# A change to a kernel

A Trainium2 kernel in raw Bass. Each change is traced through the code before it is run; then its result is given, and at the end why.

## The inputs

From the reference program:

~~~python
D_MODEL = 1024
BATCH = 1
SEQ = 256
DEPTH = 2
N_EVEN = (DEPTH + 1) // 2
N_ODD = DEPTH // 2
HEAD_DIM = 64
ATT_HEADS = D_MODEL // (2 * HEAD_DIM)
ATT_WIDTH = ATT_HEADS * HEAD_DIM
ROPE_DIM = HEAD_DIM // 4
ROPE_THETA = 500000.0
DILATED_BRANCHES = ((128, 1), (512, 4), (2048, 16))
ATT_BLOCK = 128
NEG_INF = -1e30
SSM_WIDTH = D_MODEL - ATT_WIDTH
SSM_GROUP = 16
SSM_GROUPS = SSM_WIDTH // SSM_GROUP
SSM_STATE = 64
EVEN_IN = 3 * ATT_WIDTH + SSM_WIDTH
LRU_WIDTH = D_MODEL
LRU_BLOCKS = 4
LRU_BLOCK_DIM = LRU_WIDTH // LRU_BLOCKS
CONV_WIDTH = 4
RG_C = 8.0
FFN_HIDDEN = -(-8 * D_MODEL // (3 * 256)) * 256
NORM_EPS = 1e-6
GRID_W = 64
ROPE_THETA_2 = 10000.0
Q_BLOCK = 128
EPS = 1e-6
N_MIXERS = 2
N_MEM = 256
MEM_HEADS = 4
MEM_HEAD_DIM = 128
MEM_W = MEM_HEADS * MEM_HEAD_DIM
MLA_HEADS = 8
MLA_Q_RANK = 384
MLA_KV_RANK = 256
MLA_NOPE = 128
MLA_ROPE = 64
MLA_V = 128
MLA_IN_W = MLA_Q_RANK + MLA_KV_RANK + MLA_ROPE
GQA_HEADS = 8
GQA_KV_HEADS = 2
GQA_HEAD_DIM = 128
def setup_inputs(seed=0):
    out = dict(first_inputs(seed))
    for name, value in second_inputs(seed + 1).items():
        if name != "x":
            out[name + "_2"] = value
    return out
def setup_inputs(seed=0):
    import zlib
    import numpy as np
    out = dict(_drawn_inputs(seed))
    spreads = {}
    factors = {'s5_a_re': 8.0,
     'rg_conv_b': 2.902,
     'rg_b_r': 8.0,
     'rg_b_i': 8.0,
     'mem_norm_2': 8.0,
     'norm_mix_2': 6.133,
     'memq_norm_2': 8.0,
     'memk_norm_2': 8.0,
     'mla_q_a_norm_2': 8.0,
     'mla_kv_a_norm_2': 8.0,
     'mla_q_norm_2': 8.0,
     'mla_k_norm_2': 8.0,
     'gqa_q_norm_2': 8.0,
     'gqa_k_norm_2': 8.0}
    for name, (base, spread) in spreads.items():
        noise = np.random.default_rng([zlib.crc32(name.encode()), seed]).standard_normal(out[name].shape)
        drawn = base * np.exp(spread * noise) if base else spread * noise
        out[name] = __import__('jax').numpy.asarray(drawn.astype(out[name].dtype))
    for name, factor in factors.items():
        out[name] = (out[name] * factor).astype(out[name].dtype)
    return out
~~~

## The kernel

This version passes the check below. Parts that the changes do not touch are left out, as marked.

~~~python
import numpy as np
import concourse.bass as bass
from concourse import mybir
from collections import namedtuple
from contextlib import ExitStack
F = 2816
# ... lines 7 to 12 stand in the diff
    return [[cut(name, lead, k, 2, [(0, 1024)])] for k in range(0, nkt, 2)]
def nat(name, lead, cols, nkt=8, per=4):
    return [[cut(name, lead, k, per, cols)] for k in range(0, nkt, per)]
# ... lines 16 to 21 left out
def plan():
    p = {}
    order = []
    def add(key, chunks):
        p[key] = list(range(len(order), len(order) + len(chunks)))
        order.extend(chunks)
# ... lines 28 to 34 stand in the diff
        if g > 1:
            add(f"rg{g - 2}", [[("rg", 2 * g - 4), ("rg", 2 * g - 3)]])
# ... lines 37 to 94 left out
        elif name in ("s5_a_re", "s5_a_im"):
# ... lines 96 to 100 left out
    return np.ascontiguousarray(np.concatenate(parts, axis=1))
def s5_layout(inputs):
    out = []
    for name in ("s5_b_re", "s5_b_im"):
        b = inputs[name][0].reshape(4, 4, 2, 64, 16)
        w = np.zeros((4, 4, 2, 16, 2, 64), np.float32)
# ... lines 107 to 115 stand in the diff
    col = np.tile(np.arange(64, dtype=np.float32), 4)
    ax = dim // 2
    inv = (np.float32(10000.0) ** (-np.arange(0, ax, 2, dtype=np.float32) / np.float32(ax))).astype(np.float32)
    cs, sn = [], []
    for pos in (row, col):
        ang = (pos[:, None] * inv).astype(np.float32)
# ... lines 122 to 125 left out
def tables():
# ... lines 127 to 131 left out
    two = lambda a: a.reshape(2, 128, 256).transpose(1, 0, 2).reshape(128, 512)
# ... lines 133 to 146 left out
class Tally:
    def __init__(self):
        self.n = 0
    def up(self):
# ... lines 151 to 160 stand in the diff
Signals = namedtuple("Signals", SIGNALS)
# ... lines 162 to 171 left out
def program(nc, A, PLAN, NCH):
    f32, f32r, i32 = mybir.dt.float32, mybir.dt.float32r, mybir.dt.int32
    ALU, ACT, AX = mybir.AluOpType, mybir.ActivationFunctionType, mybir.AxisListType
    MUL, ADD, SUB = ALU.mult, ALU.add, ALU.subtract
    TWO_PI = 6.283185307179586
    MAGIC = 12582912.0
# ... lines 178 to 181 left out
    with top:
        S = Signals(*[top.enter_context(nc.semaphore("s_" + n)) for n in SIGNALS.split()])
        scope = [top]
        def sb(name, shape, dt=f32):
            return scope[-1].enter_context(nc.sbuf_tensor(name, shape, dt))
        X = sb("X", [128, 2, 1024])
        HTh, HTl = sb("HTh", [128, 8, 256], f32r), sb("HTl", [128, 8, 256], f32r)
        YAh, YAl = sb("YAh", [128, 12, 256], f32r), sb("YAl", [128, 12, 256], f32r)
        RAW = sb("RAW", [128, NR, CH])
        WH, WL = sb("WH", [128, NW, CH], f32r), sb("WL", [128, NW, CH], f32r)
        BC = sb("BC", [128, 1024])
# ... lines 193 to 196 left out
        YG = sb("YG", [128, 2, 1024])
        JK = sb("JK", [128, 1024])
        PS = top.enter_context(nc.psum_tensor("PS", [128, 8, 512], f32))
        def col(name, i=0, n=1):
            return cst[:, COL[name] + i:COL[name] + i + n]
        def pair(b):
            return PS[:, b, :].rearrange("p (a c) -> p a c", a=2)
        def quad(a):
            return a[:, :, :].rearrange("p a (b k) -> p a b k", b=2)
# ... lines 206 to 213 left out
        with ExitStack() as sc:
            scope.append(sc)
            cbias = sb("cbias", [128, 2, 256])
            tt = sb("tt", [128, 256])
            inv = sb("inv", [128, 8])
            uT = sb("uT", [128, 4, 256])
            Qn, Kn, Vn = sb("Qn", [128, 2, 512]), sb("Kn", [128, 2, 512]), sb("Vn", [128, 2, 512])
# ... lines 221 to 245 stand in the diff
        with ExitStack() as sc:
            scope.append(sc)
# ... lines 248 to 257 left out
        with ExitStack() as sc:
# ... lines 259 to 266 left out
            RP, RQ = (BC[:, 512 * i:512 * i + 512].rearrange("p (h d) -> p h d", d=64) for i in range(2))
# ... lines 268 to 284 left out
            scope.pop()
# ... lines 286 to 292 stand in the diff
        FPAIRS = ((0, 1), (6, 7), (2, 3))
        def ydst(f, k):
            return (YAh, YAl, k) if k < 12 else (FB[f][0], FB[f][1], k - 12)
# ... lines 296 to 315 left out
        def pe(e):
            def mm3(out, ah, al, bh, bl, start, stop):
                e.matmul(out, ah, bh, start=start, stop=False)
                e.matmul(out, ah, bl, start=False, stop=False)
                return e.matmul(out, al, bh, start=False, stop=stop)
            def transp(out, src):
                p = src.shape[0]
                return e.transpose(out, src, ident[0:p, 0:p])
# ... lines 324 to 327 left out
            def four(b, src, jp, before=None):
                for j in range(2):
                    for t in range(2):
                        if before:
                            before(j, t)
                        o = j * 256 + t * 128
                        tk = transp(PS[:, b, o:o + 128], src[:, t, 128 * (2 * jp + j):128 * (2 * jp + j) + 128])
                return tk
            def turn(ed, t):
                for j in range(2):
                    if ed:
                        e.wait_ge(S.x, x_n(ed, t, j))
                    for i in range(4):
                        k = 4 * j + i
                        tk = transp(PS[:, 4 + 2 * t + j, 128 * i:128 * i + 128], X[:, t, 128 * k:128 * k + 128])
                    tk.then_inc(S.turn, 1)
# ... lines 344 to 408 left out
            def ffn(f, ed, free1=None):
# ... lines 410 to 422 left out
                for g in range(1, 11):
                    def freed(k, t):
                        if k == 0 and g > 2:
                            e.wait_ge(S.an, gt_n(f, g - 3, t))
# ... lines 427 to 470 stand in the diff
                        e.wait_ge(S.pairs, 6)
# ... lines 472 to 499 left out
                    tk.then_inc(S.pv, 1)
                def finish(g):
                    if g == 0:
                        e.wait_ge(S.pta, 5)
                    four(2, Y0, 0, lambda j, t: e.wait_ge(S.yt, 2 * g + t + 1) if j == 0 else None).then_inc(S.ytp, 1)
                for h in range(10):
                    if h < 8:
                        products(h)
                    step(h)
# ... lines 509 to 578 left out
            e.wait_ge(S.c_x0, 16)
            turn(0, 0)
            edge_mm(PLAN["ev_u"], 4, 512, (0, 1), 0, lambda: e.wait_ge(S.c_x1, 16))
# ... lines 582 to 594 stand in the diff
                if t == 0:
                    e.wait_ge(S.ev, 5 + jp)
                e.wait_ge(S.rope, 1)
# ... lines 598 to 611 left out
            def v_free(k, t):
                if k == 0:
                    e.wait_ge(S.ev, 3 + t)
            rows_mm(PLAN["ev_q"], 4, 8, 512, HT, (2, 3), hook=behind_q)
# ... lines 616 to 640 stand in the diff
                    if g == 3:
                        e.wait_ge(S.mlo, 2 + 2 * jp)
                    elif g:
# ... lines 644 to 816 left out
        def act(e):
# ... lines 818 to 820 left out
            def feed(c):
                while n_split[0] <= min(c + NW, NCH - 1):
                    n = n_split[0]
                    e.wait_ge((S.w0, S.w1, S.w2)[n % NR], 16 * (n // NR + 1))
                    if n >= NW:
                        e.wait_ge(S.used, n - NW + 1)
                    split_hi(n)
                    n_split[0] = n + 1
            def copy(out, src, scale=1.0):
                return e.activation(out, src, ACT.Copy, scale=scale)
            GAINS = (("norm_mix_pre", 0), ("norm_ffn_pre", 0), ("norm_mix_pre", 8), ("norm_ffn_pre", 8),
                     ("norm_mix_2", 0), ("norm_ffn_2", 0), ("norm_mix_2", 8), ("norm_ffn_2", 8))
            def turn(ed, t):
                name, gi = GAINS[ed]
                ts = slice(128 * t, 128 * t + 128)
                for j in range(2):
                    e.wait_ge(S.turn, turn_n(ed, t, j))
                    for i in range(4):
                        k = 4 * j + i
                        tk = copy(HTh[:, k, ts], PS[:, 4 + 2 * t + j, 128 * i:128 * i + 128], col(name, gi + k))
                    tk.then_inc(S.hthi, 1)
# ... lines 842 to 854 left out
            def edge_mm(cs, ed):
                turn(ed, 1)
                feed(cs[0] - 1)
                row_squares(ed)
                feed(cs[0])
# ... lines 860 to 965 left out
            e.wait_ge(S.c_x1, 16)
            edge_mm(PLAN["ev_u"], 0)
            e.wait_ge(S.used, PLAN["ev_u"][1] + 1)
# ... lines 969 to 1017 stand in the diff
                    copy(dst[:, 2 * jp:2 * jp + 2, :], pair(banks[jp]), scale).then_inc(S.pairs, 1)
# ... lines 1019 to 1024 stand in the diff
                    seg_a(0)
# ... lines 1026 to 1031 stand in the diff
                if ci == 0:
                    pairs(1, QT, (0, 1), 0.125)
                    seg_b(1)
# ... lines 1035 to 1043 left out
            def attn_out(n, b, i0):
                e.wait_ge(S.ytp, n)
                copy(YAh[:, i0:i0 + 2, :], pair(b)).then_inc(S.oh, 1)
            def attention0():
# ... lines 1048 to 1058 stand in the diff
                        for t in range(2):
                            n = 128 * (t + 1)
# ... lines 1061 to 1065 left out
                    if 0 <= h - 1 < 8:
                        dst, src = PT0[:, (h - 1) % 2, :, :].rearrange("p t k -> p (t k)"), PS[:, 2 + (h - 1) % 2, :]
                        e.wait_ge(S.tp, h)
                        if h - 1 > 1:
                            e.wait_ge(S.pv, h - 2)
                        copy(dst[:, 0:256], src[:, 0:256])
                        copy(dst[:, 384:512], src[:, 384:512]).then_inc(S.pta, 1)
# ... lines 1073 to 1085 stand in the diff
                for t in range(2):
                    copy(ZN[:, g % 2, t, :], PS[:, pr[t], :], st[:, 2 + t:3 + t]).then_inc(S.zo, 1)
# ... lines 1088 to 1324 left out
        def dve(e):
# ... lines 1326 to 1329 left out
            def feed(c):
                while n_split[0] <= min(c + NW, NCH - 1):
                    n = n_split[0]
                    e.wait_ge(S.hi, n + 4)
                    split_lo(n)
                    n_split[0] = n + 1
            def rest(out, src, hi, gain=None):
                if gain is None:
                    return e.tensor_tensor(out, src, hi.bitcast(f32), SUB)
                return e.scalar_tensor_tensor(out, src, gain, hi.bitcast(f32), MUL, SUB)
            GAINS = (("norm_mix_pre", 0), ("norm_ffn_pre", 0), ("norm_mix_pre", 8), ("norm_ffn_pre", 8),
                     ("norm_mix_2", 0), ("norm_ffn_2", 0), ("norm_mix_2", 8), ("norm_ffn_2", 8))
            def turn(ed, t):
                name, gi = GAINS[ed]
                ts = slice(128 * t, 128 * t + 128)
                for j in range(2):
                    e.wait_ge(S.hthi, turn_n(ed, t, j))
                    for i in range(4):
                        k = 4 * j + i
                        rest(HTl[:, k, ts], PS[:, 4 + 2 * t + j, 128 * i:128 * i + 128], HTh[:, k, ts], col(name, gi + k)).then_inc(S.htlo, 1)
            def variance(name, out, ss, n):
                e.tensor_scalar(out, ss, 1.0 / n, 1e-6, MUL, ADD).then_inc(S.var, 1)
            def row_var(ed):
                e.wait_ge(S.rowsq, 2 * ed + 2)
                variance(f"row{ed}", st[:, 2:4], st[:, 2:4], 1024)
# ... lines 1355 to 1371 left out
            def edge_mm(cs, ed):
                turn(ed, 1)
                feed(cs[0] - 1)
                row_var(ed)
                feed(cs[0])
# ... lines 1377 to 1381 left out
            def wide_mm(cs, ed, behind=None, after=()):
                for ci, c in enumerate(cs[:-2]):
                    if ci == 0 and behind:
                        behind()
# ... lines 1386 to 1395 stand in the diff
                if ed < 8:
                    turn(ed, 0)
                e.wait_ge(S.used, cs[-1] + 1)
                add(ed, 1)
            def ffn(f, ed):
# ... lines 1401 to 1412 left out
                def fold(g):
                    hi, lo, j = ydst(f, 2 * g)
# ... lines 1415 to 1477 left out
            e.wait_ge(S.pa, PA["N1"])
            e.tensor_scalar(N1, N1, -1.0, TWO_PI / 4, MUL, ADD).then_inc(S.pd, pd.up())
            AR, AI = col("s5_a_re", 0, 16), col("s5_a_im", 0, 16)
# ... lines 1481 to 1489 stand in the diff
            e.tensor_tensor(DEN, N1, N2, ADD).then_inc(S.pd, pd.up())
            e.wait_ge(S.pd, PD["DEN"])
# ... lines 1492 to 1499 left out
            e.tensor_tensor(N2, CS, AI, MUL).then_inc(S.pd, pd.up())
            e.wait_ge(S.pd, PD["u"])
            e.tensor_tensor(FI, N1, N2, SUB).then_inc(S.pd, pd.up())
# ... lines 1503 to 1584 stand in the diff
                else:
                    seg_a(0)
# ... lines 1587 to 1599 left out
            def attn_lo(n, b, i0):
                e.wait_ge(S.oh, n)
                rest(YAl[:, i0:i0 + 2, :], pair(b), YAh[:, i0:i0 + 2, :]).then_inc(S.ol, 1)
            def divide(G, hs, Y, den, banks, at, wd, dv_, last_ex, last_pv, turned):
# ... lines 1604 to 1609 left out
                for t in range(2):
                    e.tensor_tensor(Y[:, t, :].rearrange("p (h d) -> p h d", d=dv_),
                                    PS[:, banks[t], at[t]:at[t] + wd].rearrange("p (h d) -> p h d", d=dv_),
                                    den[:, t, hs].unsqueeze(2).to_broadcast([128, 4, dv_]), MUL).then_inc(S.yt, 1)
            def attention0():
# ... lines 1615 to 1625 stand in the diff
                    if h < 8:
                        for t in range(2):
# ... lines 1628 to 1632 left out
                            e.tensor_tensor_reduce(out=SM0[:, h % 2, t, 0:n], in0=PS[:, h % 2, 256 * t:256 * t + n], in1=cbias[:, t, 0:n],
                                                   scale=-1.0, scalar=3e38, op0=ADD, op1=ALU.min, accum_out=M0[:, h, t:t + 1]).then_inc(S.mx, 1)
                    if h == 5 or h == 9:
                        g = h // 8
# ... lines 1637 to 1651 stand in the diff
                if g == 0:
# ... lines 1653 to 1890 left out
        def pool(e):
# ... lines 1892 to 1897 left out
            def mem_rows():
                for t in range(2):
                    e.dma_start(MN[:, t, :], A["mem"][128 * t:128 * t + 128, :]).then_inc(S.c_mem, 16)
# ... lines 1901 to 1907 stand in the diff
            for n, Z in enumerate((Qn, Kn)):
                for t in range(2):
# ... lines 1910 to 1921 left out
                    e.wait_ge(S.ropes, ropes.n)
                    tk = e.tensor_tensor(zv[:, :, 8:16], RA[:, :, 8:16], RB[:, :, 0:8], ADD)
                    if t:
# ... lines 1925 to 1930 stand in the diff
            power("row1", 2, 2)
# ... lines 1932 to 1970 left out
        def sync(e):
# ... lines 1972 to 1979 left out
            e.dma_start(inv[:, :], A["tab"][:, 896:904]).then_inc(S.c_i, 16)
            weights(0)
            e.dma_start(X[:, 1, :], A["x"][128:256, :]).then_inc(S.c_x1, 16)
# ... lines 1983 to 1992 stand in the diff
                e.wait_ge(S.x, x_n(8, t, 0))
                e.dma_start(A["out"][128 * t:128 * t + 128, 0:512], X[:, t, 0:512]).then_inc(S.c_o0, 16)
            e.wait_ge(S.c_o0, 32)
# ... lines 1996 to 2011 left out
def kernel(**inputs):
# ... lines 2013 to 2015 left out
    PLAN, order = plan()
    tab, tab2 = tables()
    rows = np.concatenate([a["norm_mix_post"][0], a["norm_mix_post"][1], a["norm_ffn_post"][0], a["norm_ffn_post"][1],
# ... lines 2019 to 2031 left out
    A = {n: nc.dram_tensor("in_" + n, v.shape, mybir.dt.from_np(v.dtype), kind="ExternalInput").ap() for n, v in arrays.items()}
# ... lines 2033 to 2036 left out
~~~

## The check

Each version is built for the chip and then run in the instruction-level simulator with its race detector on. The run must end, and the outputs must be finite and agree with the reference within bounds. A version can fail by a data race, a semaphore race, a deadlock, NaN or inf, wrong values, a read of memory that it has not written, or a refusal by the build. The simulator fills memory that was never written with NaN and refuses most reads of bytes that still belong to an earlier tile. The race detector takes semaphore waits and drains, with what follows from them, as order. Queue order serves between TensorE's matmuls and transposes, except in the row-tile case below; on another engine it does not order a compute instruction's write after an earlier compute instruction's read, whatever the distance. It also counts as data races, when nothing orders them, two engines on one PSUM bank and 32-partition quadrant, reads included; two matmuls from different row tiles of one tiling mode into one bank and quadrant; and two Pool instructions in which different Q7 cores both read or both write the same 16 partitions, the cores being counted from each operand's start partition. A wait on an engine's compute instruction covers its earlier compute instructions. Most reads of SBUF or PSUM bytes last written under another tensor's name are refused, padding included.

## Change 1, to the kernel above

~~~diff
--- before.py
+++ after.py
@@ -7,6 +7,7 @@
 CH = 2048
 NR = 3
 NW = 3
+EV_OUT = (4, 6, 0, 2)
 def cut(name, lead, k0, nk, cols):
     return ("mat", name, lead, k0, nk, tuple(cols))
 def wide(name, lead, nkt):
@@ -28,7 +29,7 @@
     for key, c in (("u", 1536), ("q", 0), ("k", 512), ("v", 1024)):
         add("ev_" + key, nat("ev_w_in", 0, [(c, 512)]))
     add("glu", nat("s5_w_glu", 0, [(0, 512)], 4))
-    add("ev_out", wide("ev_w_out", 0, 8))
+    add("ev_out", [[cut("ev_w_out", 0, k, 2, [(0, 1024)])] for k in EV_OUT])
     add("ffn0", ffn_chunks("ffn_w_gate", "ffn_w_up", 0, "ffn_w_down", 0))
     for g in range(4):
         add(f"od{g}", nat("od_w_in", 0, [(512 * g, 512)]))
@@ -107,9 +108,14 @@
         for g in range(2):
             w[:, :, g, :, g, :] = b[:, :, g].transpose(0, 1, 3, 2)
         out.append(w.transpose(1, 2, 3, 0, 4, 5).reshape(128, 512))
-    for name in ("s5_c_re", "s5_c_im"):
-        c = inputs[name][0].reshape(16, 2, 16, 64)
-        out.append(c.transpose(1, 3, 0, 2).reshape(128, 256))
+    for name in ("s5_b_re", "s5_b_im", "s5_c_re", "s5_c_im"):
+        m = inputs[name][0]
+        m = m if "_b_" in name else m.transpose(0, 2, 1)
+        m = m.reshape(16, 2, 64, 16)
+        w = np.zeros((2, 64, 16, 2, 16), np.float32)
+        for g in range(2):
+            w[g, :, :, g, :] = m[:, g].transpose(1, 0, 2)
+        out.append(w.reshape(128, 512))
     return np.ascontiguousarray(np.concatenate(out, axis=1))
 def rope_tables(dim):
     row = np.repeat(np.arange(4, dtype=np.float32), 64)
@@ -151,10 +157,10 @@
         self.n += 1
         return 1
 SIGNALS = """w0 w1 w2 hi lo used
-    c_c c_id c_x0 c_x1 c_p c_i c_t c_B c_C c_m c_b0 c_bc c_tb c_gr c_mem c_o0 c_o1
+    c_c c_id c_x0 c_x1 c_p c_i c_t c_B c_C c_m c_S c_bc c_tb c_gr c_mem c_o0 c_o1
     fills half turn hthi htlo x yg sq ssum var rs rowsq hsq
     rsx th sg an fold yhi ylo
-    pa pd dv ev pairs uq rope ropes bu ang sab trig nr bread cp ch w ssm gy gh gl
+    pa pd dv ev pairs uq rope ropes bhalf bu ang sab trig nr bread bet bbe k0p k0 ch w ssm gy gh gl
     qk mx ex tp pta ptd pv yt ytp oh ol glua glud
     lama lamd zo zt xg conv cph cpl gt tg odth odaa b4 b1 b2 b3 b8 b9 b10
     mt mhi mlo msq qpr kz vm z nz gturn gout ct cth ctl gq kv kpp kpt qpp qpt"""
@@ -221,25 +227,29 @@
             QT, KT = sb("QT", [128, 4, 256]), sb("KT", [128, 4, 256])
             yq = sb("yq", [128, 4, 256])
             BB = sb("BB", [128, 2, 4, 128])
-            CC = sb("CC", [128, 2, 16, 16])
+            BBe = sb("BBe", [128, 2, 4, 128])
+            CFo, CFe = sb("CFo", [128, 2, 16, 32]), sb("CFe", [128, 2, 16, 32])
+            K0 = sb("K0", [128, 4, 32])
             pos = sb("pos", [128, 2], i32)
             s5 = sb("s5", [128, 16, 16])
             DT, R, THE, PH, SN, CS, N1, N2, DEN, FR, FI = (s5[:, i, :] for i in range(11))
+            ARE, R2 = s5[:, 11, :], s5[:, 12, :]
             ang, angn = sb("ang", [128, 2, 8]), sb("angn", [128, 2, 8])
             rc, rsn = sb("rc", [128, 2, 2, 8]), sb("rsn", [128, 2, 2, 8])
             posf = sb("posf", [128, 2])
-            CP = sb("CP", [128, 3, 4, 128])
-            CF = sb("CF", [128, 3, 16, 16])
-            CT_ = sb("CT", [128, 16, 16])
-            cosT, sinT = sb("cosT", [128, 4, 256]), sb("sinT", [128, 4, 256])
-            T2, TN = (JK[:, 512 * i:512 * i + 512].rearrange("p (a b) -> p a b", a=2) for i in range(2))
-            W = [sb(f"W{i}", [128, 2, 256]) for i in range(4)]
+            cosT, sinT = sb("cosT", [128, 8, 128]), sb("sinT", [128, 8, 128])
+            T2, TN = (JK[:, 512 * i:512 * i + 512].rearrange("p (a b) -> p a b", a=4) for i in range(2))
+            W = [sb(f"W{i}", [128, 4, 128]) for i in range(4)]
+            CT_, CU_ = (W[i][:, :, :].rearrange("p a (b c) -> p (a b) c", c=32) for i in range(2))
+            BS = BC[:, :].rearrange("p (r j c) -> p r j c", r=2, j=16)
+            CC, AB = (YG[:, i, :].rearrange("p (r j c) -> p r j c", r=2, j=16) for i in range(2))
             hp = sb("hp", [128, 1])
-            T0, T1 = (YG[:, i, :].rearrange("p (a b) -> p a b", a=4) for i in range(2))
+            G0, G1 = (YG[:, i, :].rearrange("p (a b) -> p a b", a=8) for i in range(2))
+            T0 = YG[:, 0, :].rearrange("p (a b) -> p a b", a=4)
             RA, RB = sb("RA", [128, 8, 16]), sb("RBb", [128, 8, 16])
             PT0 = sb("A0PT", [128, 2, 2, 256])
             M0, den0 = sb("A0M", [128, 8, 2]), sb("A0den", [128, 2, 8])
-            P0, SM0, Y0 = quad(Kn), quad(Qn), CC[:, :, :, :].rearrange("p r j c -> p r (j c)")
+            P0, SM0, Y0 = quad(Kn), quad(Qn), YG[:, 1, 0:512].rearrange("p (t k) -> p t k", t=2)
             scope.pop()
         FB[0] = ffn_buffers("ffn0")
         KM, VM = sb("KM", [128, 2, 4, 256]), sb("VM", [128, 2, 2, 512])
@@ -286,7 +296,7 @@
         FB[3] = ffn_buffers("ffn3")
         L = lambda i: lm[:, i, :]
         PD = numbered("R TH a1 a2 a3 a4 a5 THE PH posf g0 g1 b1 b2 b3 b4 b5 ANG ANGN N1 SN CS CSm AA AB DEN REC p q s FR r u v FI "
-                      "f1 f2 f3 f4 f5 f6 CF")
+                      "h1 h2 h3 h4 h5 AB_ R2 f1 f2 f3 f4 f5 f6 e1 e2 e3 e4 e5 CF")
         PA = numbered("DT angn N1 rope SN CS")
         FFNS = ("ffn0", "ffn1", "ffn2", "ffn3")
         WHEN = (3, 5, 5, 5, 5, 3, 3, 3)
@@ -427,44 +437,80 @@
                     rows_mm(cs[2 * g:2 * g + 2], 4, 8, 512, (HTh, HTl), FPAIRS[g % 3], freed)
                     fold(g - 1)
                 wide_mm(cs[22:], ed + 1, lambda k: ydst(f, k), lambda ci: e.wait_ge(S.ylo, fold_n(f, ci)), lambda: fold(10))
-            def b_u(k):
-                if k:
-                    e.wait_ge(S.bread, k)
-                for jj in (2 * (k % 2), 2 * (k % 2) + 1):
+            def b_turn():
+                e.wait_ge(S.pd, PD["AB_"])
+                for ri in range(2):
+                    for q in range(4):
+                        tk = transp(PS[:, 6 + ri, 128 * q:128 * q + 128], AB[:, ri, 4 * q:4 * q + 4, :].rearrange("p j c -> p (j c)"))
+                tk.then_inc(S.bet, 1)
+            def direct_terms():
+                e.wait_ge(S.pd, PD["CF"])
+                e.wait_ge(S.bbe, 2)
+                for q in range(4):
                     for ri in range(2):
-                        tk = e.matmul(PS[:, 4 + jj % 2, 256 * ri:256 * ri + 256], BB[32 * jj:32 * jj + 32, ri, k // 2, :],
-                                      uT[32 * jj:32 * jj + 32, k // 2, :], start=True, stop=True)
-                tk.then_inc(S.bu, 1)
-            def c_h(k):
-                e.wait_ge(S.cp, k // 2 + 1)
-                e.wait_ge(S.w, 4 * k + 4)
-                if k % 2 == 0 and k:
-                    e.wait_ge(S.ssm, k // 2)
-                for jj in (2 * (k % 2), 2 * (k % 2) + 1):
-                    for i in range(4):
-                        tk = e.matmul(PS[:, 7, 0:256], CP[:, (0, 1, 2, 2)[i], jj, :], W[i][:, jj % 2, :],
-                                      start=jj == 0 and i == 0, stop=jj == 3 and i == 3)
+                        for j in range(4):
+                            tk = e.matmul(PS[32 * j:32 * j + 32, 6, 32 * q:32 * q + 32], BS[:, ri, 4 * q + j, :], CFo[:, ri, 4 * q + j, :],
+                                          start=q == 0 and ri == 0, stop=q == 3 and ri == 1)
+                tk.then_inc(S.k0p, 1)
+            def b_u(q):
+                if q:
+                    e.wait_ge(S.bread, q)
+                for half in range(2):
+                    if half:
+                        e.wait_ge(S.bhalf, q + 1)
+                    for par, B in enumerate((BBe, BB)):
+                        for ri in range(2):
+                            for j in (2 * half, 2 * half + 1):
+                                rows, o = slice(32 * j, 32 * j + 32), 256 * half + 128 * ri
+                                tk = e.matmul(PS[:, 4 + j % 2, o:o + 128], B[rows, ri, q, :], uT[rows, q, par:256:2],
+                                              start=half == 0 and par == 0 and ri == 0, stop=half == 1 and par == 1 and ri == 1)
+                    tk.then_inc(S.bu if half else S.bhalf, 1)
+            def c_h(q):
+                if q == 0:
+                    e.wait_ge(S.k0, 1)
+                else:
+                    e.wait_ge(S.ssm, q)
+                e.wait_ge(S.w, 4 * q + 4)
+                for j in range(4):
+                    rows = slice(32 * j, 32 * j + 32)
+                    e.matmul(PS[rows, 7, 0:128], K0[rows, q, :], uT[rows, q, 0:256:2], start=True, stop=False)
+                for i in range(4):
+                    for j in range(4):
+                        e.matmul(PS[32 * j:32 * j + 32, 7, 128:256], CFo[:, i // 2, 4 * q + j, :], W[i][:, j, :], start=False, stop=False)
+                    for j in range(4):
+                        tk = e.matmul(PS[32 * j:32 * j + 32, 7, 1:128], CFe[:, i // 2, 4 * q + j, :], W[i][:, j, 0:127], start=False, stop=i == 3)
                 tk.then_inc(S.ch, 1)
-            def seg_a(k):
-                if k == 0:
+            def seg_a(q):
+                if q == 0:
                     b_u(0)
                 else:
-                    c_h(k - 1)
-            def seg_b(k):
-                if k < 7:
-                    b_u(k + 1)
+                    c_h(q - 1)
+            def seg_b(q):
+                if q < 3:
+                    b_u(q + 1)
             def pairs(src, banks, ready):
                 for jp in range(2):
                     four(banks[jp], src, jp, lambda j, t: ready(jp, t) if j == 0 else None).then_inc(S.uq, 1)
+            def glu():
+                c = PLAN["glu"][0]
+                e.wait_ge(S.lo, c + 4)
+                e.wait_ge(S.gl, 1)
+                for k in range(4):
+                    for m in range(4):
+                        w = slice(512 * k + 128 * m, 512 * k + 128 * m + 128)
+                        tk = mm3(PS[:, 4 + m // 2, 256 * (m % 2):256 * (m % 2) + 256], WH[:, c % NW, w], WL[:, c % NW, w],
+                                 YAh[:, 8 + k, :], YAl[:, 8 + k, :], k == 0 and m % 2 == 0, k == 3 and m % 2 == 1)
+                tk.then_inc(S.used, 1)
             def attention0():
                 def step(h):
                     if h == 0:
                         seg_b(2)
+                    elif h == 1:
                         seg_a(3)
-                    elif h % 2:
-                        seg_b((h + 5) // 2)
-                    else:
-                        seg_a((h + 6) // 2)
+                    elif h == 3:
+                        c_h(3)
+                    elif h == 6:
+                        glu()
                 def products(h):
                     b, pr = h % 2, slice(64 * (h % 2), 64 * (h % 2) + 64)
                     if h == 0:
@@ -582,13 +628,16 @@
             def behind_q(ci):
                 if ci == 0:
                     pairs(Qn, (4, 5), lambda jp, t: e.wait_ge(S.ev, t + 1) if jp == 0 else None)
+                    b_turn()
                 else:
                     e.wait_ge(S.c_B, 16)
                     e.wait_ge(S.pairs, 2)
+                    e.wait_ge(S.bbe, 2)
                     seg_a(0)
             def behind_k(ci):
                 if ci == 0:
                     seg_b(0)
+                    direct_terms()
                 else:
                     seg_a(1)
             def q_ready(jp, t):
@@ -616,25 +665,12 @@
             rows_mm(PLAN["ev_k"], 4, 8, 512, HT, (0, 1), k_free, behind_k)
             rows_mm(PLAN["ev_v"], 4, 8, 512, HT, (2, 3), v_free, behind_v)
             attention0()
-            c_h(7)
-            c = PLAN["glu"][0]
-            e.wait_ge(S.lo, c + 4)
-            e.wait_ge(S.bread, 8)
-            e.wait_ge(S.gl, 1)
-            for k in range(4):
-                if k == 3:
-                    e.wait_ge(S.gl, 2)
-                for m in range(4):
-                    w = slice(512 * k + 128 * m, 512 * k + 128 * m + 128)
-                    tk = mm3(PS[:, 4 + m // 2, 256 * (m % 2):256 * (m % 2) + 256], WH[:, c % NW, w], WL[:, c % NW, w],
-                             YAh[:, 8 + k, :], YAl[:, 8 + k, :], k == 0 and m % 2 == 0, k == 3 and m % 2 == 1)
-            tk.then_inc(S.used, 1)
             def ev_ready(ci):
-                if ci < 2:
-                    e.wait_ge(S.ol, 2 if ci == 0 else 2)
-                elif ci == 2:
+                if ci == 0:
                     e.wait_ge(S.glud, 2)
-            wide_mm(PLAN["ev_out"], 1, lambda k: (YAh, YAl, k), ev_ready)
+                elif ci > 1:
+                    e.wait_ge(S.ol, ci - 1)
+            wide_mm(PLAN["ev_out"], 1, lambda k: (YAh, YAl, EV_OUT[k // 2] + k % 2), ev_ready)
             ffn(0, 1)
             def od_turn(g):
                 for jp in range(2):
@@ -969,49 +1005,36 @@
             e.wait_ge(S.rs, RSTD["row0"])
             evac((0, 1), Qn, S.ev)
             feed(PLAN["ev_u"][1])
-            def angles(k):
-                C = cosT[:, 2 * (k % 2):2 * (k % 2) + 2, :]
-                if k == 0:
+            def angles(q):
+                C = cosT[:, 4 * (q % 2):4 * (q % 2) + 4, :]
+                if q == 0:
                     e.wait_ge(S.c_t, 16)
                     e.wait_ge(S.pd, PD["PH"])
-                elif k > 1:
-                    e.wait_ge(S.w, 4 * (k - 2) + 4)
-                for i in range(2):
-                    copy(C[:, i, :], tt[:, :], PH[:, 2 * k + i:2 * k + i + 1]).then_inc(S.ang, 1)
-            def table(k):
-                C, Sn = cosT[:, 2 * (k % 2):2 * (k % 2) + 2, :], sinT[:, 2 * (k % 2):2 * (k % 2) + 2, :]
-                e.wait_ge(S.nr, k + 1)
+                elif q > 1:
+                    e.wait_ge(S.w, 4 * (q - 2) + 4)
+                for j in range(4):
+                    tk = copy(C[:, j, :], tt[:, 0:256:2], PH[:, 4 * q + j:4 * q + j + 1])
+                tk.then_inc(S.ang, 1)
+            def table(q):
+                C, Sn = cosT[:, 4 * (q % 2):4 * (q % 2) + 4, :], sinT[:, 4 * (q % 2):4 * (q % 2) + 4, :]
+                e.wait_ge(S.nr, q + 1)
                 e.activation(C, TN[:, :, :], ACT.Abs).then_inc(S.sab, 1)
                 e.activation(Sn, TN[:, :, :], ACT.Sin, scale=-6.283185)
-                if k == 0:
-                    e.wait_ge(S.fills, 3)
-                e.wait_ge(S.sab, k + 1)
+                if q == 0:
+                    e.wait_ge(S.fills, 2)
+                e.wait_ge(S.sab, q + 1)
                 e.activation(C, C, ACT.Sin, bias=hp[:, 0:1], scale=-6.283185).then_inc(S.trig, 1)
-            def gelu(n, q0, q1):
-                qs = slice(q0, q1)
-                e.wait_ge(S.ssm, q1)
-                e.activation(yq[:, qs, :], yq[:, qs, :], ACT.Gelu_apprx_tanh).then_inc(S.gy, 1)
-                e.wait_ge(S.gy, n + 1)
-                copy(YAh[:, 8 + q0:8 + q1, :], yq[:, qs, :]).then_inc(S.gh, 1)
-            def seg_a(k):
-                if k < 7:
-                    angles(k + 1)
-                if k == 6:
-                    gelu(0, 0, 3)
-            def seg_b(k):
-                if k < 7:
-                    table(k + 1)
-                if k % 2 == 0:
-                    if k == 0:
-                        e.wait_ge(S.fills, 2)
-                        e.wait_ge(S.pd, PD["CF"])
-                    else:
-                        e.wait_ge(S.ch, k)
-                    for jj in range(4):
-                        for half in range(2):
-                            ps = slice(64 * half, 64 * half + 64)
-                            tk = copy(CP[ps, :, jj, 32 * jj + 16 * half:32 * jj + 16 * half + 16], CF[ps, :, 2 * k + jj, :])
-                    tk.then_inc(S.cp, 1)
+            def gelu():
+                e.wait_ge(S.ssm, 4)
+                e.activation(yq[:, :, :], yq[:, :, :], ACT.Gelu_apprx_tanh).then_inc(S.gy, 1)
+                e.wait_ge(S.gy, 1)
+                copy(YAh[:, 8:12, :], yq[:, :, :]).then_inc(S.gh, 1)
+            def seg_a(q):
+                if q < 3:
+                    angles(q + 1)
+            def seg_b(q):
+                if q < 3:
+                    table(q + 1)
             def pairs(n, dst, banks, scale=1.0):
                 for jp in range(2):
                     e.wait_ge(S.uq, 2 * n + jp + 1)
@@ -1019,6 +1042,9 @@
             def behind_q(ci):
                 if ci == 0:
                     pairs(0, uT, (4, 5))
+                    e.wait_ge(S.bet, 1)
+                    for ri in range(2):
+                        copy(BBe[:, ri, :, :], PS[:, 6 + ri, :].rearrange("p (q s) -> p q s", q=4)).then_inc(S.bbe, 1)
                     angles(0)
                     table(0)
                 else:
@@ -1026,6 +1052,8 @@
             def behind_k(ci):
                 if ci == 0:
                     seg_b(0)
+                    e.wait_ge(S.k0p, 1)
+                    copy(K0[:, :, :], PS[:, 6, 0:128].rearrange("p (q o) -> p q o", q=4)).then_inc(S.k0, 1)
                 else:
                     seg_a(1)
             def behind_v(ci):
@@ -1048,11 +1076,18 @@
                 def step(h):
                     if h == 0:
                         seg_b(2)
+                    elif h == 1:
                         seg_a(3)
-                    elif h % 2:
-                        seg_b((h + 5) // 2)
-                    else:
-                        seg_a((h + 6) // 2)
+                    elif h == 4:
+                        gelu()
+                    elif h == 7:
+                        c = PLAN["glu"][0]
+                        feed(c)
+                        e.wait_ge(S.used, c + 1)
+                        e.activation(T0[:, :, :], PS[:, 4:6, :].rearrange("p a (b c) -> p (a b) c", b=2), ACT.Tanh, scale=0.5).then_inc(S.glua, 1)
+                    elif h == 8:
+                        e.wait_ge(S.glud, 1)
+                        copy(YAh[:, 4:8, :], T0[:, :, :]).then_inc(S.glua, 1)
                 for h in range(10):
                     step(h)
                     if h < 8:
@@ -1073,13 +1108,6 @@
                     if h == 5 or h == 9:
                         attn_out(h // 8 + 1, 2, 2 * (h // 8))
             attention0()
-            gelu(1, 3, 4)
-            c = PLAN["glu"][0]
-            feed(c)
-            e.wait_ge(S.used, c + 1)
-            e.activation(T0[:, :, :], PS[:, 4:6, :].rearrange("p a (b c) -> p (a b) c", b=2), ACT.Tanh, scale=0.5).then_inc(S.glua, 1)
-            e.wait_ge(S.glud, 1)
-            copy(YAh[:, 4:8, :], T0[:, :, :]).then_inc(S.glua, 1)
             wide_mm(PLAN["ev_out"], 1)
             ffn(0, 1)
             def od_evac(g, pr):
@@ -1386,10 +1414,8 @@
                     feed(c)
                     if ci < len(after):
                         after[ci]()
-                if ed == 1:
-                    e.wait_ge(S.c_b0, 16)
-                elif ed <= 4:
-                    e.wait_ge(S.c_bc, 16 * (ed - 1))
+                if ed <= 4:
+                    e.wait_ge(S.c_bc, 16 * ed)
                 e.wait_ge(S.half, ed)
                 add(ed, 0)
                 feed(cs[-2])
@@ -1481,9 +1507,9 @@
             e.wait_ge(S.pa, PA["SN"])
             e.tensor_tensor(SN, SN, R, MUL).then_inc(S.pd, pd.up())
             e.wait_ge(S.pa, PA["CS"])
-            e.tensor_tensor(CS, CS, R, MUL).then_inc(S.pd, pd.up())
+            e.tensor_tensor(ARE, CS, R, MUL).then_inc(S.pd, pd.up())
             e.wait_ge(S.pd, PD["CS"])
-            e.tensor_scalar(CS, CS, -1.0, None, ADD).then_inc(S.pd, pd.up())
+            e.tensor_scalar(CS, ARE, -1.0, None, ADD).then_inc(S.pd, pd.up())
             e.tensor_tensor(N1, AR, AR, MUL).then_inc(S.pd, pd.up())
             e.tensor_tensor(N2, AI, AI, MUL).then_inc(S.pd, pd.up())
             e.wait_ge(S.pd, PD["AB"])
@@ -1503,82 +1529,102 @@
             e.wait_ge(S.pd, PD["v"])
             e.tensor_tensor(FI, FI, DEN, MUL).then_inc(S.pd, pd.up())
             feed(-1)
-            edge_mm(PLAN["ev_u"], 0)
+            wide16 = lambda a: a.unsqueeze(2).to_broadcast([128, 16, 32])
+            ar, ai, fr, fi = wide16(ARE), wide16(SN), wide16(FR), wide16(FI)
+            def late_b():
+                e.wait_ge(S.c_S, 16)
+                e.tensor_tensor(AB[:, 0, :, :], BS[:, 0, :, :], ar, MUL).then_inc(S.pd, pd.up())
+                e.tensor_tensor(CT_, BS[:, 1, :, :], ai, MUL).then_inc(S.pd, pd.up())
+                e.wait_ge(S.pd, PD["h2"])
+                e.tensor_tensor(AB[:, 0, :, :], AB[:, 0, :, :], CT_, SUB).then_inc(S.pd, pd.up())
+                e.tensor_tensor(AB[:, 1, :, :], BS[:, 0, :, :], ai, MUL).then_inc(S.pd, pd.up())
+                e.tensor_tensor(CU_, BS[:, 1, :, :], ar, MUL).then_inc(S.pd, pd.up())
+                e.wait_ge(S.pd, PD["h5"])
+                e.tensor_tensor(AB[:, 1, :, :], AB[:, 1, :, :], CU_, ADD).then_inc(S.pd, pd.up())
+            turn(0, 1)
+            feed(PLAN["ev_u"][0] - 1)
+            row_var(0)
+            late_b()
+            feed(PLAN["ev_u"][0])
             feed(PLAN["ev_u"][1])
-            fr = FR.unsqueeze(2).to_broadcast([128, 16, 16])
-            fi = FI.unsqueeze(2).to_broadcast([128, 16, 16])
+            e.tensor_tensor(R2, R, R, MUL).then_inc(S.pd, pd.up())
             e.wait_ge(S.c_C, 16)
-            e.wait_ge(S.pd, PD["FI"])
-            e.tensor_tensor(CF[:, 0, :, :], CC[:, 0, :, :], fr, MUL).then_inc(S.pd, pd.up())
-            e.tensor_tensor(CT_[:, :, :], CC[:, 1, :, :], fi, MUL).then_inc(S.pd, pd.up())
+            e.wait_ge(S.pd, PD["AB_"])
+            e.tensor_tensor(CFo[:, 0, :, :], CC[:, 0, :, :], fr, MUL).then_inc(S.pd, pd.up())
+            e.tensor_tensor(CT_, CC[:, 1, :, :], fi, MUL).then_inc(S.pd, pd.up())
             e.wait_ge(S.pd, PD["f2"])
-            e.tensor_tensor(CF[:, 0, :, :], CF[:, 0, :, :], CT_[:, :, :], SUB).then_inc(S.pd, pd.up())
-            e.wait_ge(S.pd, PD["f3"])
-            e.tensor_scalar(CF[:, 1, :, :], CF[:, 0, :, :], -1.0, None, MUL)
-            e.tensor_tensor(CF[:, 2, :, :], CC[:, 0, :, :], fi, MUL).then_inc(S.pd, pd.up())
-            e.tensor_tensor(CT_[:, :, :], CC[:, 1, :, :], fr, MUL).then_inc(S.pd, pd.up())
+            e.tensor_tensor(CFo[:, 0, :, :], CFo[:, 0, :, :], CT_, SUB).then_inc(S.pd, pd.up())
+            e.tensor_tensor(CFo[:, 1, :, :], CC[:, 0, :, :], fi, MUL).then_inc(S.pd, pd.up())
+            e.tensor_tensor(CU_, CC[:, 1, :, :], fr, MUL).then_inc(S.pd, pd.up())
             e.wait_ge(S.pd, PD["f5"])
-            e.tensor_tensor(CF[:, 2, :, :], CF[:, 2, :, :], CT_[:, :, :], ADD).then_inc(S.pd, pd.up())
+            e.scalar_tensor_tensor(CFo[:, 1, :, :], CFo[:, 1, :, :], -1.0, CU_, MUL, SUB).then_inc(S.pd, pd.up())
             e.wait_ge(S.pd, PD["f6"])
-            e.tensor_scalar(CF[:, 2, :, :], CF[:, 2, :, :], -1.0, None, MUL).then_inc(S.pd, pd.up())
-            def table(k):
-                C, Sn = cosT[:, 2 * (k % 2):2 * (k % 2) + 2, :], sinT[:, 2 * (k % 2):2 * (k % 2) + 2, :]
-                if k > 1:
-                    e.wait_ge(S.w, 4 * (k - 2) + 4)
-                for i in range(2):
-                    e.wait_ge(S.ang, 2 * k + i + 1)
-                    e.tensor_scalar(Sn[:, i, :], C[:, i, :], MAGIC, None, ADD).then_inc(S.dv, dv.up())
-                if k:
-                    e.wait_ge(S.trig, k)
+            e.tensor_tensor(CFe[:, 0, :, :], CFo[:, 0, :, :], ar, MUL).then_inc(S.pd, pd.up())
+            e.tensor_tensor(CT_, CFo[:, 1, :, :], ai, MUL).then_inc(S.pd, pd.up())
+            e.wait_ge(S.pd, PD["e2"])
+            e.tensor_tensor(CFe[:, 0, :, :], CFe[:, 0, :, :], CT_, ADD).then_inc(S.pd, pd.up())
+            e.tensor_tensor(CFe[:, 1, :, :], CFo[:, 1, :, :], ar, MUL).then_inc(S.pd, pd.up())
+            e.tensor_tensor(CU_, CFo[:, 0, :, :], ai, MUL).then_inc(S.pd, pd.up())
+            e.wait_ge(S.pd, PD["e5"])
+            e.tensor_tensor(CFe[:, 1, :, :], CFe[:, 1, :, :], CU_, SUB).then_inc(S.pd, pd.up())
+            def table(q):
+                C, Sn = cosT[:, 4 * (q % 2):4 * (q % 2) + 4, :], sinT[:, 4 * (q % 2):4 * (q % 2) + 4, :]
+                e.wait_ge(S.ang, q + 1)
+                e.tensor_scalar(Sn, C, MAGIC, None, ADD).then_inc(S.dv, dv.up())
+                if q:
+                    e.wait_ge(S.trig, q)
                 e.wait_ge(S.dv, dv.n)
                 e.scalar_tensor_tensor(TN[:, :, :], Sn, MAGIC, C, SUB, SUB).then_inc(S.nr, 1)
-            def slots(k):
-                a = slice(2 * (k % 2), 2 * (k % 2) + 2)
-                return cosT[:, a, :], sinT[:, a, :], T0[:, a, :], T1[:, a, :]
-            def gelu_lo(n, q0, q1):
-                e.wait_ge(S.gh, n + 1)
-                rest(YAl[:, 8 + q0:8 + q1, :], yq[:, q0:q1, :], YAh[:, 8 + q0:8 + q1, :]).then_inc(S.gl, 1)
+            def slots(q):
+                a = slice(4 * (q % 2), 4 * (q % 2) + 4)
+                return cosT[:, a, :], sinT[:, a, :], G0[:, a, :], G1[:, a, :]
+            def gelu_lo():
+                e.wait_ge(S.gh, 1)
+                rest(YAl[:, 8:12, :], yq[:, :, :], YAh[:, 8:12, :]).then_inc(S.gl, 1)
             def skip(q):
-                e.wait_ge(S.ch, 2 * q + 2)
-                e.scalar_tensor_tensor(yq[:, q, :], uT[:, q, :], col("s5_d", q), PS[:, 7, 0:256], MUL, ADD).then_inc(S.ssm, 1)
+                two = lambda a: a.rearrange("p (t two) -> p two t", two=2)
+                e.wait_ge(S.ch, q + 1)
+                e.scalar_tensor_tensor(two(yq[:, q, :]), two(uT[:, q, :]), col("s5_d", q),
+                                       PS[:, 7, 0:256].rearrange("p (two t) -> p two t", two=2), MUL, ADD).then_inc(S.ssm, 1)
             rotated = {}
-            def seg_a(k):
-                C, Sn, A0, A1 = slots(k)
-                br, bi = PS[:, 4:6, 0:256], PS[:, 4:6, 256:512]
-                e.wait_ge(S.bu, k + 1)
-                e.wait_ge(S.trig, k + 1)
-                if k:
-                    e.wait_ge(S.w, 4 * k)
-                e.tensor_tensor(A0, br, C, MUL).then_inc(S.dv, dv.up())
-                e.tensor_tensor(A1, bi, C, MUL).then_inc(S.dv, dv.up())
-                e.tensor_tensor(T2[:, :, :], bi, Sn, MUL).then_inc(S.dv, dv.up())
+            def seg_a(q):
+                C, Sn, A0, A1 = slots(q)
+                br, bi = (PS[:, 4:6, :].rearrange("p b (h r t) -> p r h b t", h=2, r=2)[:, i] for i in range(2))
+                four = lambda a: a.rearrange("p (h b) t -> p h b t", h=2)
+                e.wait_ge(S.bu, q + 1)
+                e.wait_ge(S.trig, q + 1)
+                if q:
+                    e.wait_ge(S.w, 4 * q)
+                e.tensor_tensor(four(A0), br, four(C), MUL).then_inc(S.dv, dv.up())
+                e.tensor_tensor(four(A1), bi, four(C), MUL).then_inc(S.dv, dv.up())
+                e.tensor_tensor(four(T2), bi, four(Sn), MUL).then_inc(S.dv, dv.up())
                 e.wait_ge(S.dv, dv.n)
                 e.tensor_tensor(A0, A0, T2[:, :, :], ADD).then_inc(S.dv, dv.up())
                 e.wait_ge(S.dv, dv.n)
-                e.tensor_tensor(T2[:, :, :], br, Sn, MUL).then_inc(S.bread, 1)
-                e.wait_ge(S.bread, k + 1)
+                e.tensor_tensor(four(T2), br, four(Sn), MUL).then_inc(S.bread, 1)
+                e.wait_ge(S.bread, q + 1)
                 e.tensor_tensor(A1, A1, T2[:, :, :], SUB).then_inc(S.dv, dv.up())
-                rotated[k] = dv.n
-                if k and k % 2 == 0:
-                    skip(k // 2 - 1)
-                if k == 6:
-                    gelu_lo(0, 0, 3)
-            def seg_b(k):
-                C, Sn, A0, A1 = slots(k)
-                if k < 7:
-                    table(k + 1)
-                if k == 0:
+                rotated[q] = dv.n
+                if q:
+                    skip(q - 1)
+            def seg_b(q):
+                C, Sn, A0, A1 = slots(q)
+                if q < 3:
+                    table(q + 1)
+                if q == 0:
                     e.wait_ge(S.pd, PD["CF"])
-                e.wait_ge(S.dv, rotated[k])
-                for i in range(2):
-                    rj = R[:, 2 * k + i:2 * k + i + 1].to_broadcast([128, 256])
-                    e.tensor_tensor_scan(A0[:, i, :], rj, A0[:, i, :], 0.0, MUL, ADD).then_inc(S.dv, dv.up())
-                    e.tensor_tensor_scan(A1[:, i, :], rj, A1[:, i, :], 0.0, MUL, ADD).then_inc(S.dv, dv.up())
-                if k:
-                    e.wait_ge(S.ch, k)
+                e.wait_ge(S.dv, rotated[q])
+                for j in range(4):
+                    rj = R2[:, 4 * q + j:4 * q + j + 1].to_broadcast([128, 128])
+                    e.tensor_tensor_scan(A0[:, j, :], rj, A0[:, j, :], 0.0, MUL, ADD).then_inc(S.dv, dv.up())
+                    e.tensor_tensor_scan(A1[:, j, :], rj, A1[:, j, :], 0.0, MUL, ADD).then_inc(S.dv, dv.up())
+                if q:
+                    e.wait_ge(S.ch, q)
                 e.wait_ge(S.dv, dv.n)
-                for i in range(4):
-                    e.tensor_tensor(W[i][:, :, :], (A0, A1)[i % 2], (C, Sn)[i in (1, 2)], MUL).then_inc(S.w, 1)
+                e.tensor_tensor(W[0][:, :, :], A0, C, MUL).then_inc(S.w, 1)
+                e.scalar_tensor_tensor(W[1][:, :, :], A1, -1.0, Sn, MUL, MUL).then_inc(S.w, 1)
+                e.tensor_tensor(W[2][:, :, :], A0, Sn, MUL).then_inc(S.w, 1)
+                e.tensor_tensor(W[3][:, :, :], A1, C, MUL).then_inc(S.w, 1)
             def behind_q(ci):
                 if ci == 0:
                     table(0)
@@ -1615,11 +1661,23 @@
                 def step(h):
                     if h == 0:
                         seg_b(2)
+                    elif h == 1:
                         seg_a(3)
-                    elif h % 2:
-                        seg_b((h + 5) // 2)
-                    else:
-                        seg_a((h + 6) // 2)
+                    elif h == 2:
+                        seg_b(3)
+                    elif h == 3:
+                        skip(3)
+                    elif h == 5:
+                        gelu_lo()
+                    elif h == 8:
+                        feed(PLAN["glu"][0])
+                        e.wait_ge(S.glua, 1)
+                        e.tensor_scalar(T0[:, :, :], T0[:, :, :], 0.5, 0.5, MUL, ADD).then_inc(S.dv, dv.up())
+                        e.wait_ge(S.dv, dv.n)
+                        e.tensor_tensor(T0[:, :, :], T0[:, :, :], yq[:, :, :], MUL).then_inc(S.glud, 1)
+                    elif h == 9:
+                        e.wait_ge(S.glua, 2)
+                        rest(YAl[:, 4:8, :], T0[:, :, :], YAh[:, 4:8, :]).then_inc(S.glud, 1)
                 e.wait_ge(S.c_m, 16)
                 for h in range(10):
                     step(h)
@@ -1637,15 +1695,6 @@
                         divide(g, slice(4 * g, 4 * g + 4), Y0, den0, (6, 6), (0, 256), 256, 64, 8 * g + 8, 4 * g + 4, g)
                         attn_lo(g + 1, 2, 2 * g)
             attention0()
-            skip(3)
-            gelu_lo(1, 3, 4)
-            feed(PLAN["glu"][0])
-            e.wait_ge(S.glua, 1)
-            e.tensor_scalar(T0[:, :, :], T0[:, :, :], 0.5, 0.5, MUL, ADD).then_inc(S.dv, dv.up())
-            e.wait_ge(S.dv, dv.n)
-            e.tensor_tensor(T0[:, :, :], T0[:, :, :], yq[:, :, :], MUL).then_inc(S.glud, 1)
-            e.wait_ge(S.glua, 2)
-            rest(YAl[:, 4:8, :], T0[:, :, :], YAh[:, 4:8, :]).then_inc(S.glud, 1)
             wide_mm(PLAN["ev_out"], 1)
             ffn(0, 1)
             def conv(g):
@@ -1901,7 +1950,6 @@
             e.memset(mh[:, :], -0.5).then_inc(S.fills, 1)
             e.wait_ge(S.fills, 1)
             power("row0", 2, 2)
-            e.memset(CP[:, :, :, :], 0.0).then_inc(S.fills, 1)
             e.memset(hp[:, 0:1], TWO_PI / 4).then_inc(S.fills, 1)
             ropes = Tally()
             e.wait_ge(S.pa, PA["rope"])
@@ -1925,6 +1973,8 @@
                         tk.then_inc(S.rope, 1)
                     else:
                         tk.then_inc(S.ropes, ropes.up())
+            e.wait_ge(S.k0p, 1)
+            e.dma_start(BC[:, :], A["rows"][:, 0:1024]).then_inc(S.c_bc, 16)
             power("p10", 0)
             power("p11", 1)
             gain_row(2, 1)
@@ -1983,10 +2033,10 @@
             weights(1)
             weights(2)
             e.dma_start(tt[:, :], A["tab"][:, 640:896]).then_inc(S.c_t, 16)
+            e.dma_start(BC[:, :], A["s5"][:, 1024:2048]).then_inc(S.c_S, 16)
             e.dma_start(BB[:, :, :, :], A["s5"][:, 0:1024].rearrange("p (r q s) -> p r q s", r=2, q=4)).then_inc(S.c_B, 16)
-            e.dma_start(CC[:, :, :, :], A["s5"][:, 1024:1536].rearrange("p (r j c) -> p r j c", r=2, j=16)).then_inc(S.c_C, 16)
+            e.dma_start(YG[:, 0, :], A["s5"][:, 2048:3072]).then_inc(S.c_C, 16)
             e.dma_start(cbias[:, :, :], A["tab"][:, 128:640].rearrange("p (t k) -> p t k", t=2)).then_inc(S.c_m, 16)
-            e.dma_start(BC[:, :], A["rows"][:, 0:1024]).then_inc(S.c_b0, 16)
             for c in range(NR, NCH):
                 weights(c)
             for t in range(2):
~~~

### Trace

1. The hunks, in order.
- `EV_OUT`: the ev_out chunks go to k order 4, 6, 0, 2.
- `s5_layout`: four 512-column parts replace the C parts, so `s5` has 3072 columns.
- Signals: `c_b0` and `cp` go; `c_S bhalf bet bbe k0p k0` come.
- Buffers: BBe, CFo, CFe, K0; BS lies in BC, CC/AB and G0/G1 in YG, CT_/CU_ in W, Y0 in YG row 1. CP, CF and old CC go.
- PD names h1..AB_, R2, e1..CF.
- PE: b_turn (banks 6, 7), direct_terms (6), b_u (4, 5), c_h (7), glu inside attention, new ev_ready.
- ACT: angles, table, gelu, the BBe and K0 copies, tanh at h=7.
- DVE: late_b, the CFo/CFe chain, four-state segments, the gate at h=8 and 9, `c_bc` at 16·ed.
- Pool: one memset fewer, and the BC load after `k0p`. Sync: two new loads.

2. Algebra. With x_t = A x_{t-1} + B u_t, odd states obey x_{2m+1} = A² x_{2m-1} + AB u_{2m} + B u_{2m+1}. `enumerate((BBe, BB))` pairs AB with even columns and B with odd ones. R2 = R·R, and `tt[:, 0:256:2]` doubles the phase. Even output is C'A x_{2m-1} + K0 u_{2m}; c_h writes `PS[..., 1:128]` from `W[..., 0:127]`, a shift of one. CFo is (Re, -Im) of C·f. CFe0 = CFo0·ar + CFo1·ai and CFe1 = CFo1·ar - CFo0·ai are Re and -Im of C'A. W0+W1 = A0·C - A1·S and W2+W3 = A0·S + A1·C match `i // 2`. The algebra holds.

3. Layout. B and C are [128 state, 16, 32], block diagonal in g. Columns 1024:2048 go to BC and 2048:3072 to YG row 0, each exactly 1024 wide. Transposing `AB[:, ri, 4q:4q+4, :]` puts (j, c) on partitions and state in columns, as BB has it. K0 lands as row 32j+u, column 32q+o, which `K0[rows, q, :]` reads.

4. PD count. late_b makes six increments h1..AB_, then R2, f1..f6, and e1..e5 with CF. Are reused temporaries ordered? f2 writes CT_ after h3's read: `PD["AB_"]` closes it. f5 writes CU_ after the same wait. e2 and e5 follow `PD["f6"]`, which covers f3 and f6. seg_b(0) writes W after `PD["CF"]`. FI precedes h1 in the count, so FR and FI are complete for f1.

5. YG aliases. seg_a(0) writes G0 over CC and G1 over AB. DVE's own wait on f6 covers its CC reads. PE read AB in b_turn, and seg_a(0) waits `S.bu` 1, posted later on PE. Y0 overwrites G1 at h=5: DVE passed `skip(3)` (ch 4), and c_h(3) waited w 16. Tanh writes T0 over G0 after `S.used`, hence after gl and the same chain. The first aliased bytes come from the C DMA or from DVE, all under YG's name.

6. Banks 6 and 7. Does b_turn overwrite turn(0,1) while DVE still reads? `PD["AB_"]` comes after turn(0,1) on DVE, and that turn had waited `hthi`; a wait on an engine's compute instruction covers its earlier compute instructions.

7. b_u row tiles. In half 0, j=0 fills bank 4 and j=1 bank 5; in half 1, j=2 and 3 fill the same banks from other row tiles. That would be a conflict, but `e.wait_ge(S.bhalf, q + 1)` stands between, and the increment on the last half-0 matmul covers the earlier ones. The sole start, half=par=ri=0, clears each bank's bits once; every other column range then overwrites on first write and accumulates for par=1, per the Trainium skill's PSUM page. `S.bread` q protects the next trip. The DVE view gives index 2h+b = j.

8. c_h and direct_terms. K0 uses row tile 32j into quadrant j of bank 7 only, so no two 32-row tiles share a quadrant. The K=128 matmuls that follow in that quadrant use a different tiling mode, not another row tile of the same mode. Start on K0 clears quadrant j; columns 128:256 overwrite at i=0 and accumulate after. The Trainium skill's TensorE page permits tile positions 0/32/64/96. direct_terms starts at q=ri=0 in each quadrant; later q columns find clear bits.

9. Does dropping DVE's wait on w in table(q) expose sin slots? For q=2 it writes slots 0:4 last read by W of q=0. It waits ang 3; ACT's angles(2) waited w 4. Closed transitively. Seg_a(2) itself waits w 8.

10. BC. BS readers are DVE (before AB_) and PE direct_terms. Pool waits `k0p` 1 before its DMA. add(1) waits c_bc 16, add(2) 32: the old 16·(ed-1) plus the new first load. gain_row's body is left out. Fills: hp is now the second, and ACT waits 2.

11. Attention order. PE c_h(3) at h=3 needs w 16 from DVE h=2; DVE skip(3) at h=3 needs ch 4; ACT gelu at h=4 needs ssm 4; DVE gelu_lo at h=5 needs gh; PE glu at h=6 needs gl, posted before DVE's divide; ACT h=7 needs used c+1; DVE h=8 needs ACT's feed and glua 1, both posted at h=7; ACT h=8 needs glud 1. Each arrow points to an equal or earlier h. ACT's feed(c) splits up to chunk c+3, which needs glu's own `used`, already issued. PE products(3) needs scores of head 1 only. No cycle. The removed `bread 8` wait is covered by gl, later on DVE than seg_a(3).

12. ev_out. Chunk 0 waits glud 2, covering YA 4:8; chunk 2 waits ol 1 (YA 0:2), chunk 3 ol 2 (YA 2:4). `EV_OUT[k // 2] + k % 2` pairs weights with rows.

13. Space per partition: added 4096 + 8192 + 512 = 12800 bytes; removed 6144 + 3072 + 1024 + 2048 = 12288. Growth is 512 bytes; the total cannot be formed. Strided fp32 operands and three free dims in tensor_tensor are legal.

14. Weighing. No fault follows from the printed lines. The riskiest access is b_u's second half into banks 4 and 5 from other row tiles, closed by the `bhalf` wait. Residual doubt lies in row_squares, gain_row and mixed tiling modes in bank 7. The forecast is a pass.

Verdict before the run: it passes the check (chance of passing: 77 in 100).

### Result

The version failed with a data race.

~~~text
PsumBankConflict: PSUM bank conflict (core 0): Activation READ(PS) and the earlier PE WRITE(PS) both use PSUM bank 2, partitions 0-31, and nothing orders them: the earlier instruction is PE instruction #615 and engine Activation is only synchronized with PE instructions through #600.
Prior Instruction I-5162 :  PE Matmult out=[dt.float32@PS_set+1024:[[4096, 128], [1, 512]]] in=[dt.float32r@WH_set:[[6144, 128], [1, 512]], dt.float32r@YAl_set+1152:[[3072, 128], [1, 128]]] start_tensor_calc=False stop_tensor_calc=False tile_size=(128, 128) tile_position=(0, 0) 
Current Instruction I-812 : ACT Activation wait:S[s_ytp]>=2 out=[dt.float32r@YAh_set+512:[[3072, 128], [1, 512]]] in=[dt.float32@PS_set+1024:[[4096, 128], [1, 512]], 0, 1, 0] func=ActivationFunctionType.Copy  update:S[s_oh]++1
~~~

## Trying a fix

The ACT instruction that waits `S.ytp` for 2 is `attn_out(2, 2, 2)`, reading the second head group's turned rows from bank 2. The earlier PE matmul, #615, reads `YAl_set+1152`: 1152 = 4·256 + 128, so k=4, t=1, the first entry of `EV_OUT`. It writes bank 2, offset 1024. PE has seen ACT only through what `S.glud` 2 carries. DVE posts that in `step(9)`, before its `divide` and `attn_lo(2, 2, 2)`, and ACT posts `glua` 2 at h=8, before `attn_out(2)`. The old `ev_ready(0)` waited `S.ol` 2, after both readers; the new line waits `S.glud` alone. A repair must keep both readers off ev_out's bank. Restoring `S.ol` 2 there would cancel the early start, so the turned rows move to bank 7, idle after `skip(3)`. DVE's read in `attn_lo` is the same slip.

~~~diff
--- before.py
+++ after.py
@@ -548,5 +548,5 @@
                     if g == 0:
                         e.wait_ge(S.pta, 5)
-                    four(2, Y0, 0, lambda j, t: e.wait_ge(S.yt, 2 * g + t + 1) if j == 0 else None).then_inc(S.ytp, 1)
+                    four(7, Y0, 0, lambda j, t: e.wait_ge(S.yt, 2 * g + t + 1) if j == 0 else None).then_inc(S.ytp, 1)
                 for h in range(10):
                     if h < 8:
@@ -1107,5 +1107,5 @@
                         copy(dst[:, 384:512], src[:, 384:512]).then_inc(S.pta, 1)
                     if h == 5 or h == 9:
-                        attn_out(h // 8 + 1, 2, 2 * (h // 8))
+                        attn_out(h // 8 + 1, 7, 2 * (h // 8))
             attention0()
             wide_mm(PLAN["ev_out"], 1)
@@ -1694,5 +1694,5 @@
                         g = h // 8
                         divide(g, slice(4 * g, 4 * g + 4), Y0, den0, (6, 6), (0, 256), 256, 64, 8 * g + 8, 4 * g + 4, g)
-                        attn_lo(g + 1, 2, 2 * g)
+                        attn_lo(g + 1, 7, 2 * g)
             attention0()
             wide_mm(PLAN["ev_out"], 1)
~~~

Bank 7's last use is `skip(3)`, before the `divide` whose `S.yt` PE awaits. The second group's `S.yt` also follows `attn_lo(1)`, hence both first readers. Ev_out waits `S.ol` 2 before its last chunk, ahead of the edge's turn into bank 7. That ev_out stays within banks 0 to 3, and that the left-out PV step waits for the last `pta`, is likely but not printed. A further fault hidden by the first remains possible. Chance of passing: 82 in 100.

The patched version passed the check.

The run confirms that bank 7 clears the conflict; the patched version was not run on a chip. It cures the fault, adds no wait and keeps the chunk order and early start. By the printed order only the second group had to move. The "must" in the try is too strong: restoring the wait on `S.ol` 2 before the first chunk would also order both readers, at the cost of the early start. Not only `S.glud` 2 orders PE: `finish(1)` waits `S.yt` 3 and 4, posted later but before `attn_lo(2)`. The forecast guessed at left-out lines.

## Why change 1 failed

Two engines may not use one PSUM bank and quadrant without order between them, reads included. The rule comes from the check and from the Trainium skill's PSUM page. Before the change `e.wait_ge(S.ol, 2 if ci == 0 else 2)` protected these lines: DVE's read, itself after ACT's `S.oh`, had freed the bank first.

By that page a run on the chip could go wrong too (not run): accesses that collide raise an error and mostly return wrong reads, and an early matmul could overwrite the unread group.

The trace in hindsight. Step 12 went wrong. It read "Chunk 0 waits glud 2, covering YA 4:8" and the `S.ol` waits as guards of the operands in YA only. It did not ask which banks ev_out writes, or what the removed wait had protected besides YA. Step 6 followed banks 6 and 7, step 7 banks 4 and 5; no step followed bank 2 out of attention. Step 11 looked for cycles and so did not see that `glud` 2 precedes the second divide.

The printed code was enough to raise the question, though the body of PE's `wide_mm` is left out. `four(2, Y0, 0, ...)` and `attn_out(h // 8 + 1, 2, 2 * (h // 8))` put the last group in bank 2. An ev_out result of 256 rows by 1024 columns fills four banks, and `turn` uses 4 to 7, which leaves likely 0 to 3. `wide_mm` follows `attention0()` on PE at once.

Step 14's naming of `b_u` as the riskiest access was therefore misplaced, and its forecast of a pass was wrong.

To carry over. When a change weakens or replaces a wait before an accumulation, check not only that its operands are ready. Check also whether the old wait freed the PSUM banks which the accumulation overwrites, and if so, that something else still orders their last readers first.
